# A change to a kernel

A Trainium2 kernel in Tile. Each change is traced through the code before it is run; then its result is given, and at the end why.

## The inputs

From the reference program:

~~~python
D_MODEL = 2048
BATCH = 1
SEQ = 256
DEPTH = 1
CHUNK = 64
Q_BLOCK = 128
EPS = 1e-6
SB_HEADS = 4
HEAD_DIM = 128
SB_WIDTH = SB_HEADS * HEAD_DIM
FOX_HEADS = 4
FOX_WIDTH = FOX_HEADS * HEAD_DIM
SSM_HEAD_DIM = 64
SSM_HEADS = 16
SSM_INNER = SSM_HEADS * SSM_HEAD_DIM
SSM_GROUPS = 2
SSM_STATE = 128
CONV_WIDTH = 4
SSM_CONV_DIM = SSM_INNER + 2 * SSM_GROUPS * SSM_STATE
N_BRANCH = 3
IN_PROJ_SIZES = (SB_WIDTH, SB_WIDTH, SB_WIDTH,
                 FOX_WIDTH, FOX_WIDTH, FOX_WIDTH, FOX_HEADS,
                 SSM_INNER, SSM_CONV_DIM, SSM_HEADS,
                 N_BRANCH * D_MODEL)
IN_PROJ_WIDTH = sum(IN_PROJ_SIZES)
N_EXPERTS = 16
N_EXPERT_GROUPS = 4
EXPERTS_PER_GROUP = N_EXPERTS // N_EXPERT_GROUPS
TOPK_GROUPS = 1
TOP_K = 2
D_FF_EXPERT = 1024
kernel_name = 'hybrid_sb_fox_ssd_moe_encoder'
~~~

The reference program's inputs, by name, type and shape:

~~~text
x: float32 [1, 256, 2048]
c: float32 [1, 2048]
w_ada: float32 [1, 2048, 12288]
b_ada: float32 [1, 12288]
g_norm_mix: float32 [1, 2048]
w_in: float32 [1, 2048, 11796]
b_fgate: float32 [1, 4]
g_q_fox: float32 [1, 128]
g_k_fox: float32 [1, 128]
conv_w: float32 [1, 4, 1536]
conv_b: float32 [1, 1536]
dt_bias: float32 [1, 16]
a_log: float32 [1, 16]
d_skip: float32 [1, 16]
g_ssm_norm: float32 [1, 1024]
w_branch_sb: float32 [1, 512, 2048]
w_branch_fox: float32 [1, 512, 2048]
w_branch_ssm: float32 [1, 1024, 2048]
w_out: float32 [1, 2048, 2048]
g_norm_ffn: float32 [1, 2048]
w_router: float32 [2048, 16]
b_router: float32 [16]
w_e_gate: float32 [1, 16, 2048, 1024]
w_e_up: float32 [1, 16, 2048, 1024]
w_e_down: float32 [1, 16, 1024, 2048]
~~~

## The kernel

This version passes the check below. Parts that the changes do not touch are left out, as marked.

~~~python
import math
from contextlib import ExitStack, contextmanager, nullcontext
import concourse.bass as bass
import concourse.tile as tile
from concourse import mybir
from concourse.masks import make_identity
from concourse._compat import with_exitstack
F32 = mybir.dt.float32
F32R = mybir.dt.float32r
BF16 = mybir.dt.bfloat16
U32 = mybir.dt.uint32
I32 = mybir.dt.int32
AF = mybir.ActivationFunctionType
ALU = mybir.AluOpType
AX = mybir.AxisListType
PSUM = bass.MemoryType.PSUM
DRAM = bass.MemoryType.DRAM
P = 128
D = 2048
KD = D // P
S = 256
NT = S // P
EPS = 1e-6
NH = 4
SSM_H = 16
SSM_I = 1024
CONV = 1536
NE = 16
FF = 1024
CAP = 64
C_SBQ, C_SBK, C_SBV = 0, 512, 1024
C_FXQ, C_FXK, C_FXV, C_FXF = 1536, 2048, 2560, 3072
C_Z, C_XBC, C_DT, C_GATE = 3076, 4100, 5636, 5652
SCALE = 128 ** -0.5
NEG = -1.0e30
ADA1 = 1.1
ADA2 = 0.85
NAT = 3
ROT2 = 12
GR = ((0, 4), (4, 8), (8, 16))
MODN = (2, 2, 4, 4, 4)
MODR = (1.0, 1.2)
NRAWC = 3
NRAW2 = 2
NRAWB = 1
WG0 = (2, 3, 4, 5)
NEARLY = 3
WG1 = (3, 7, 11, 15)
WD1 = (3, 7)
WG = (3, 7, 11, 15)
WD = ()
NLATE = 14
WG2 = (3, 7, 11, 15)
WD2 = (3, 7)
WT = ()
NRAW = 6
@with_exitstack
def kernel_body(
    ctx: ExitStack,
    tc: tile.TileContext,
    x, c, w_ada, b_ada, g_norm_mix, w_in, b_fgate, g_q_fox, g_k_fox, conv_w, conv_b,
    dt_bias, a_log, d_skip, g_ssm_norm, w_branch_sb, w_branch_fox, w_branch_ssm, w_out,
    g_norm_ffn, w_router, b_router, w_e_gate, w_e_up, w_e_down, out,
):
    nc = tc.nc
    act, dve, pool, pe, sp = nc.scalar, nc.vector, nc.gpsimd, nc.tensor, nc.sync
    ctx.enter_context(nc.allow_non_contiguous_dma(reason="rows of weight chunks, broadcast rows"))
    x_v = x[0].rearrange("(t p) d -> p t d", p=P)
    out_v = out[0].rearrange("(t p) d -> p t d", p=P)
    w_ada_v = w_ada[0].rearrange("(k p) n -> p k n", p=P)
    w_in_v = w_in[0].rearrange("(k p) n -> p k n", p=P)
    def open_pool(**kw):
        st = ctx.enter_context(ExitStack())
        return st, st.enter_context(tc.tile_pool(**kw))
    const = ctx.enter_context(tc.tile_pool(name="const", bufs=1, side="left"))
    wraw = ctx.enter_context(tc.tile_pool(name="wraw", bufs=NRAW, side="left"))
    wspl = ctx.enter_context(tc.tile_pool(name="wspl", bufs=3, side="left"))
# ... lines 78 to 80 left out
    ident = const.tile([P, P], F32)
    make_identity(nc, ident)
    ones = const.tile([P, P], F32)
    dve.memset(ones, 1.0)
    def tri(name, op, on, scale=1, width=P, dt=F32, pl=None):
        t = (pl or ui).tile([P, width], dt, name=name)
        pool.memset(t, on)
        pool.affine_select(out=t[:, 0:P], in_=t[:, 0:P], pattern=[[scale, P]], compare_op=op,
                           fill=0.0, base=0, channel_multiplier=-scale)
        return t
# ... lines 91 to 93 left out
    nones = ui.tile([P, P], F32)
    dve.memset(nones, -1.0)
    ogt = ui.tile([P, 2 * P], F32)
    dve.memset(ogt[:, 0:P], 1.0)
    dve.tensor_copy(ogt[:, P:2 * P], gt)
    negm = ui.tile([P, P], F32)
# ... lines 100 to 102 left out
    R_GS, R_CB, R_CW, R_GQ, R_GK = 32, 40, 52, 100, 101
    crow = pre.tile([KD, P], F32)
    sp.dma_start(out=crow, in_=c[0].rearrange("(k p) -> k p", p=P))
    rows = pre.tile([P, 2, P], F32)
    dve.memset(rows, 0.0)
    act.dma_start(out=rows[0:2 * KD, 1, :], in_=b_ada[0, 0:2 * D].rearrange("(k p) -> k p", p=P))
    act.dma_start(out=rows[2 * KD:3 * KD, 1, :], in_=g_norm_mix[0].rearrange("(k p) -> k p", p=P))
    for r0, src in ((R_GS, g_ssm_norm), (R_CB, conv_b),
                    (R_GQ, g_q_fox), (R_GK, g_k_fox)):
        n = src.shape[1] // P
        pool.dma_start(out=rows[r0:r0 + n, 0, :], in_=src[0].rearrange("(k p) -> k p", p=P))
    pool.dma_start(out=rows[R_CW:R_CW + 48, 0, :],
                  in_=conv_w[0].rearrange("w (k p) -> (w k) p", p=P))
    colt = ui.tile([P, 2, P], F32)
    cols = colt[:, 0, :]
    def bcast_row(name, src, n):
        t = const.tile([P, n], F32, name=name)
        pool.dma_start(out=t, in_=src.rearrange("(o n) -> o n", o=1).to_broadcast([P, n]))
        return t
# ... lines 122 to 126 left out
    iota = const.tile([P, 2 * CAP], F32)
    pool.iota(iota.rearrange("p (a s) -> p a s", s=CAP), pattern=[[0, 2], [1, CAP]], base=1,
              channel_multiplier=0, allow_small_or_imprecise_dtypes=True)
    ecnt = const.tile([P, NE], F32)
    pool.iota(ecnt, pattern=[[-1, NE]], base=NE, channel_multiplier=0,
              allow_small_or_imprecise_dtypes=True)
    id2 = const.tile([P, P], F32)
    for i in range(2):
        dve.tensor_tensor(id2[:, i * CAP:(i + 1) * CAP], ident[:, 0:CAP], ident[:, CAP:P], op=ALU.add)
    modT = const.tile([P, 2, KD], F32)
    badT = colt[:, 1, 0:2 * KD].rearrange("p (v k) -> p v k", k=KD)
    g1T = colt[:, 1, 2 * KD:3 * KD]
    cs = const.tile([P, KD], F32)
    scl_m = const.tile([P, KD], F32)
    dram = ctx.enter_context(tc.tile_pool(name="dram", bufs=1, space=DRAM))
    sumd = dram.tile([4, D], F32)
    rowd = dram.tile([4, D], F32)
    lately = [None] * 3
    @contextmanager
    def behind_lately():
        with tc.issue_after(lately[0].ins), tc.issue_after(lately[1].ins), tc.issue_after(lately[2].ins):
            yield
    def split_w(raw, n=1024):
        h = wspl.tile([P, 1024], F32R, name="wH")
        lately[0] = act.copy(h[:, 0:n], raw)
        l = wspl.tile([P, 1024], F32R, name="wL")
        lately[1] = dve.tensor_tensor(l[:, 0:n], raw, h[:, 0:n].bitcast(F32), op=ALU.subtract)
        return h, l
    def split_to(h, l, src):
        act.copy(h, src)
        dve.tensor_tensor(l, src, h.bitcast(F32), op=ALU.subtract)
    def rsqrt(p, name, ms, n):
        v = p.tile([P, n], F32, name=name + "_v")
        rsqrt.first = dve.tensor_scalar(v, ms, EPS, None, op0=ALU.add)
        r = p.tile([P, n], F32, name=name + "_r")
        rsqrt.root = act.activation(r, v, AF.Sqrt)
        dve.reciprocal(r, r)
        u = p.tile([P, n], F32, name=name + "_u")
        dve.tensor_tensor(u, r, r, op=ALU.mult)
        dve.tensor_tensor(u, u, v, op=ALU.mult)
        dve.tensor_scalar(u, u, -0.5, 1.5, op0=ALU.mult, op1=ALU.add)
        dve.tensor_tensor(r, r, u, op=ALU.mult)
        return r
    rot = [[wraw] * NRAW, 0]
    def raw_tile(pl=None):
        if pl is None:
            pl = rot[0][rot[1] % len(rot[0])]
            rot[1] += 1
        t = pl.tile([P, 2048], F32, name="wr")
        return t
    def load_w(view, k0, nk, c0, cn, pl=None):
        t = raw_tile(pl)
        v = t[:, 0:nk * cn].rearrange("p (k n) -> p k n", n=cn)
        sp.dma_start(out=v, in_=view[:, k0:k0 + nk, c0:c0 + cn])
        return t
    mxp, mx_pool = open_pool(name="mxp", bufs=2, space=PSUM)
# ... lines 183 to 186 left out
    def mx():
        pl = mx_pools[nmx[0] % len(mx_pools)]
        nmx[0] += 1
        t = pl.tile([P, 512], F32, name="mx")
        return t
# ... lines 192 to 194 left out
    def cols_prep(i):
        ps = mx()
        pe.transpose(ps[:, 0:P], rows[:, i, :], ident)
        dve.tensor_copy(colt[:, i, :], ps[:, 0:P])
    cols_prep(1)
    def ada_cols(c0, cn, acc, pl, behind):
        step = 1024 // cn
        nb, b0 = cn // P, c0 // P
# ... lines 203 to 230 left out
    def ada_rest():
        for v in (2, 4, 3, 5):
            for q in range(2):
                ac = ad.tile([P, 1024], F32, name="acc_r", bufs=2)
# ... lines 235 to 244 left out
                for i in range(2):
                    red = ad.tile([P, 512], F32, name="red")
# ... lines 247 to 250 left out
            mr = ad.tile([KD, 3, P], F32, name="red")
# ... lines 252 to 261 left out
    def ada_need(*vs):
        while not ada_have.issuperset(vs):
            next(ada_step.gen, 0)
    class Every:
        def __init__(self, gen):
            self.gen, self.t = gen, 0.0
        def __call__(self, n):
            self.t += n
            while self.t >= 1 and next(self.gen, 0) != 0:
                self.t -= 1
    ada_step = Every(ada_rest())
    def mm_tok(ps, xH, xL, kx, wH, wL, first, last, ts=range(NT)):
        for t in ts:
            o = ps[t] if isinstance(ps, list) else ps[:, t, :]
            a, b = xH[:, kx, t * P:(t + 1) * P], xL[:, kx, t * P:(t + 1) * P]
            pe.matmul(o, lhsT=a, rhs=wH, start=first, stop=False)
            pe.matmul(o, lhsT=a, rhs=wL, start=False, stop=False)
            lately[2] = pe.matmul(o, lhsT=b, rhs=wH, start=False, stop=last)
    def mm_ch(ps, nb, xH, xL, kx, wH, wL, first, last):
        for b in range(nb):
            o = ps[:, b, :]
            a, l = wH[:, b * P:(b + 1) * P], wL[:, b * P:(b + 1) * P]
            pe.matmul(o, lhsT=a, rhs=xH[:, kx, :], start=first and b % 2 == 0, stop=False,
                      skip_group_check=True)
            pe.matmul(o, lhsT=a, rhs=xL[:, kx, :], start=False, stop=False, skip_group_check=True)
            pe.matmul(o, lhsT=l, rhs=xH[:, kx, :], start=False, stop=last, skip_group_check=True)
    def as_mode(ps, mode):
        return ps if mode == "tok" else ps.rearrange("p t (b s) -> p (t b) s", s=S)
    def mm_part(pv, mode, raw, k0, nk, xH, xL, kfirst, klast):
        for h0 in range(0, nk, 2):
            wH, wL = split_w(raw[:, h0 * 512:(h0 + 2) * 512])
            for j in range(2):
                k = k0 + h0 + j
                a, l = wH[:, j * 512:(j + 1) * 512], wL[:, j * 512:(j + 1) * 512]
                if mode == "tok":
                    mm_tok(pv, xH, xL, k, a, l, k == kfirst, k == klast)
                else:
                    mm_ch(pv, 4, xH, xL, k, a, l, k == kfirst, k == klast)
    def mm_full(pv, mode, raw, k0, nk, xT, kfirst, klast):
        for j in range(nk):
            k = k0 + j
            w = raw[:, j * 512:(j + 1) * 512]
            if mode == "tok":
                for t in range(NT):
                    pe.matmul(pv[:, t, :], lhsT=xT[:, k, t * P:(t + 1) * P], rhs=w, start=k == kfirst,
                              stop=k == klast)
            else:
                for b in range(4):
                    pe.matmul(pv[:, b, :], lhsT=w[:, b * P:(b + 1) * P], rhs=xT[:, k, :],
                              start=k == kfirst and b % 2 == 0, stop=k == klast, skip_group_check=True)
    def dn_tile(pl):
        t = pl.tile([P, 2, 512], F32, name="dn")
        return t
    def project(view, ks, c0, mode, xH, xL, ada):
        pv = as_mode(dn_tile(dn_pool), mode)
        for k0 in range(ks[0], ks[1], 4):
            nk = min(4, ks[1] - k0)
            raw = load_w(view, k0, nk, c0, 512)
            mm_part(pv, mode, raw, k0, nk, xH, xL, ks[0], ks[1] - 1)
            ada()
        return pv
    hH = h_pool.tile([P, KD, S], F32R)
    hL = h_pool.tile([P, KD, S], F32R)
# ... lines 325 to 327 left out
    U = ui.tile([P, 12, S + 4], F32)
    z = ui.tile([P, NT, SSM_I], F32)
    pool.memset(U[:, :, 0:4], 0.0)
    fqT = fi.tile([P, NH, S], F32)
    fkT = fi.tile([P, NH, S], F32)
    fv = fi.tile([P, NT, 512], F32)
    qT = si.tile([P, NH, S], F32)
    kT = si.tile([P, NH, S], F32)
    v = si.tile([P, NT, 512], F32)
# ... lines 337 to 340 left out
    yT = pre.tile([P, KD, S], F32)
    def evac(dst, pv, g):
        if g == 0:
            act.copy(dst, pv)
        else:
            dve.tensor_tensor(dst, pv, dst, op=ALU.add)
    def modulation():
        k0 = 0
        for n in MODN:
            acc = pre.tile([P, 2, n * P], F32, name="acc", bufs=2)
# ... lines 351 to 360 left out
    xt = [araw.tile([P, D], F32, name="wr") for _ in range(NT)]
    for t in range(NT):
        sp.dma_start(out=xt[t], in_=x_v[:, t, :])
    msx = pre.tile([P, NT], F32)
# ... lines 365 to 373 left out
    for k2 in range(KD // 2):
        ps = mx()
# ... lines 376 to 384 left out
        tiles = [as_mode(dn_tile(pl), m) for pl, (_, m, _) in zip((dn_pool, dn_pool, ea_pool), set_sb)]
# ... lines 386 to 398 left out
        for pv, (_, _, dst) in zip(tiles, set_sb):
            evac(dst, pv, g)
    def other_set(g, st, ada):
        for c0, m, dst in st:
            evac(dst, project(w_in_v, GR[g], c0, m, hH, hL, ada), g)
    def proj(c0, mode, ada):
        return project(w_in_v, (0, KD), c0, mode, hH, hL, ada)
    mod_step = Every(mods)
    NG = len(GR)
# ... lines 408 to 420 left out
    def out_tiles(n, k):
        op, out_pool = open_pool(name="out" + n, bufs=1, side="right")
        outps.append(op)
        oH[n] = out_pool.tile([P, k, S], F32R, name="oH" + n)
        oL[n] = out_pool.tile([P, k, S], F32R, name="oL" + n)
    out_tiles("sb", 4)
    sbp, sb = open_pool(name="sbp", bufs=1, side="right")
    Z = sb.tile([P, NH, 384], F32)
    sp_ = sb.tile([P, NH, 384], F32)
    ls = sb.tile([P, NH, 384], F32)
    for h in range(NH):
        ps = mx()
# ... lines 433 to 440 left out
    def keep_past(t3):
        for c0 in (0, S):
            pool.affine_select(out=t3[:, :, c0:c0 + P], in_=t3[:, :, c0:c0 + P],
                               pattern=[[0, NH], [1, P]], compare_op=ALU.is_gt, fill=0.0,
                               base=0, channel_multiplier=-1)
    keep_past(Z)
    for h in range(NH):
        ps = mx()
# ... lines 449 to 454 left out
    def weighted_values(name, wT, vt):
        for h in range(NH):
            ps = mx()
            pe.matmul(ps[:, 0:S], lhsT=vt[:, 0, h * P:(h + 1) * P], rhs=wT[:, h, 0:S],
                      start=True, stop=False)
            pe.matmul(ps[:, P:S], lhsT=vt[:, 1, h * P:(h + 1) * P], rhs=wT[:, h, S:384],
                      start=False, stop=True)
            split_to(oH[name][:, h, :], oL[name][:, h, :], ps[:, 0:S])
# ... lines 463 to 474 left out
        wH, wL = split_w(wsm[:, g * 8:(g + 1) * 8, :].rearrange("p k n -> p (k n)"))
# ... lines 476 to 479 left out
    smT = fx.tile([P, S], F32)
    act.copy(smT, ps_sm[:, 0:S])
    ps = mx()
# ... lines 483 to 485 left out
    sm = ui.tile([P, NT, 20], F32)
    smx = ui.tile([P, NT, 20], F32)
    smt = ui.tile([P, NT, 20], F32)
    smu = ui.tile([P, NT, 20], F32)
# ... lines 490 to 505 left out
    lf = ui.tile([P, NT, NH], F32)
    dve.tensor_scalar(lf, sm[:, :, 0:4], -1.0, None, op0=ALU.mult)
    dt_ = sm[:, :, 4:20]
    la = ui.tile([P, NT, SSM_H], F32)
# ... lines 510 to 514 left out
    sq = fx.tile([P, NH, S], F32)
    gqs = const.tile([P, 1], F32)
    dve.tensor_scalar(gqs, cols[:, R_GQ:R_GQ + 1], SCALE, None, op0=ALU.mult)
    msq = fx.tile([P, 16], F32)
# ... lines 519 to 538 left out
    pT = fx.tile([P, NH, 384], F32)
    fst = fx.tile([P, NH, NT, 3], F32)
    rg0 = fx.tile([P, NH, P], F32)
    rg1 = fx.tile([P, NH, S], F32)
# ... lines 543 to 545 left out
    for h in range(NH):
        pr = fx.tile([P, 384], F32, name="pr", bufs=2)
        ps = mx()
# ... lines 549 to 572 left out
    for b in range(12):
        o = ss.tile([P, S], F32, name="cv", bufs=2)
# ... lines 575 to 581 left out
    xs = ss.tile([P, NT, SSM_I], F32)
    xdt = ss.tile([P, NT, SSM_I], F32)
# ... lines 584 to 594 left out
    cbm = ss.tile([P, 2, 384], F32)
    for g in range(2):
        ps = mx()
# ... lines 598 to 601 left out
    for c0 in (0, S):
# ... lines 603 to 607 left out
    for h8 in range(2):
        yp = [mx() for _ in range(NT)]
        for hh in range(8):
            h = h8 * 8 + hh
            R = ss.tile([P, 384], F32, name="R", bufs=2)
# ... lines 613 to 618 left out
            M = ss.tile([P, 384], F32, name="M", bufs=3)
# ... lines 620 to 630 left out
    msy = ss.tile([P, NT], F32)
# ... lines 632 to 636 left out
        ps = mx()
# ... lines 638 to 654 left out
    def m_tile(shape, dt):
        t = mt_pool.tile(shape, dt, name="m", bufs=4)
        return t
# ... lines 658 to 660 left out
    for n in range(4):
        merged = mg.tile([P, NT, 512], F32)
        for i, (name, wb, kb) in enumerate(branches):
            ps = proj(C_GATE + i * D + n * 512, "tok", lambda: ada_step(ADA2))
            sg = mg.tile([P, NT, 512], F32, name="sg")
            act.activation(sg, ps, AF.Sigmoid)
            ps = project(wb[0].rearrange("(k p) n -> p k n", p=P), (0, kb), n * 512, "tok",
                         oH[name], oL[name], lambda: ada_step(ADA2))
            if i == 0:
                dve.tensor_tensor(merged, ps, sg, op=ALU.mult)
            else:
                if i == 1:
                    dve.tensor_tensor(sg, ps, sg, op=ALU.mult)
                else:
                    for t in range(NT):
                        dve.scalar_tensor_tensor(sg[:, t, :], ps[:, t, :], ry[:, t:t + 1], sg[:, t, :],
                                                 op0=ALU.mult, op1=ALU.mult)
                dve.tensor_tensor(merged, merged, sg, op=ALU.add)
        if n == 0:
            rot[0] = [wraw] * NRAW + [wrawb] * NRAWB
        for b2 in range(2):
# ... lines 682 to 686 left out
            k = n * 4 + b2 * 2
            pv = ps.rearrange("p (k s) -> p k s", s=S)
            split_to(mH[k // 8][:, k % 8:k % 8 + 2, :], mL[k // 8][:, k % 8:k % 8 + 2, :], pv)
    mgp.close()
    for op in reversed(outps):
# ... lines 692 to 698 left out
    x2 = x2_pool.tile([P, NT, D], F32)
    fnp, fn = open_pool(name="fnp", bufs=2, side="right")
    def row_bcast(dst, v, c0, c1):
        pool.dma_start(out=dst, in_=rowd[v:v + 1, c0:c1].to_broadcast([P, c1 - c0]))
    v2 = fn.tile([P, NT, D], F32, bufs=1)
    sh3 = constb.tile([P, 256], BF16)
    sel3 = constb.tile([P, 8, CAP], BF16)
    pool.memset(sh3, 0.0)
    pool.memset(sel3, 0.0)
    for q in range(3):
        pool.affine_select(out=sel3, in_=sel3, pattern=[[-1, 8], [0, CAP]], compare_op=ALU.not_equal,
                           fill=1.0, base=-32 * q, channel_multiplier=1)
    def shift_prep():
        sh = fn.tile([P, 256], F32, name="tmp")
        pt = fn.tile([P, 256], BF16, name="tmp")
        pool.memset(sh, 0.0)
        for q in range(3):
            pool.dma_start(out=sh[32 * q:32 * q + 8, :], in_=rowd[1].rearrange("(k c) -> k c", c=256))
        for q in range(3):
            act.copy(pt, sh)
            act.copy(sh3[32 * q:32 * q + 32, :], pt[32 * q:32 * q + 32, :])
            if q < 2:
                dve.tensor_tensor(sh, sh, pt, op=ALU.subtract)
    shsc = fn.tile([P, 2, KD], F32, bufs=1)
    wr = fn.tile([P, KD, NE], F32, bufs=1)
    act.dma_start(out=wr, in_=w_router.rearrange("(k p) e -> p k e", p=P))
    def router_prep():
        mr = fn.tile([KD, 2, P], F32, name="prep", bufs=1)
        for i in range(2):
            pool.dma_start(out=mr[:, i, :], in_=rowd[1 + i].rearrange("(k p) -> k p", p=P))
        ps = mx()
# ... lines 730 to 735 left out
        ps = mx()
# ... lines 737 to 739 left out
        col = fn.tile([NE, P], F32, name="prep", bufs=1)
        dve.tensor_copy(col, ps[0:NE, 0:1].to_broadcast([NE, P]))
        ps = mx()
        pe.transpose(ps[:, 0:NE], col, ident[0:NE, 0:NE])
        dve.tensor_copy(shr, ps[:, 0:NE])
    wrA = fn.tile([P, KD, NE], F32, bufs=1)
    shr = fn.tile([P, NE], F32, bufs=1)
    wg_v = w_e_gate[0].rearrange("e (k p j) n -> e p k j n", p=P, j=2)
    wu_v = w_e_up[0].rearrange("e (k p j) n -> e p k j n", p=P, j=2)
    wd_v = w_e_down[0].rearrange("e (k j p) n -> e p k j n", p=P, j=2)
    late = []
    def load_e(view, j=2):
        t = raw_tile()
        sp.dma_start(out=t.rearrange("p (j n) -> p j n", j=j), in_=view)
        return t
    w_out_v = w_out[0].rearrange("(k p) n -> p k n", p=P)
    mss = fn.tile([P, NT, 4], F32, bufs=1)
    le_b = tri("le_b", ALU.is_ge, 1.0, width=2 * P, dt=BF16, pl=constb)
    warm = fn.tile([P, 1], F32, bufs=1)
    dve.memset(warm, 1.0)
    lgp = mx()
    for n in range(4):
        c0, c1 = n * 512, (n + 1) * 512
        gch = fn.tile([P, 2, 512], F32, bufs=1)
        row_bcast(gch[:, 0, :], 0, c0, c1)
        row_bcast(gch[:, 1, :], 2, c0, c1)
        ps = dn_tile(dn_pool)
        ps = [ps[:, 0, :], mx() if n == 3 else ps[:, 1, :]]
        for k0 in range(0, KD, 4):
            raw = load_w(w_out_v, k0, 4, c0, 512)
            if k0 + 4 < KD:
                i = k0 // 8
                mm_part(ps, "tok", raw, k0 % 8, 4, mH[i], mL[i], -8 * i, KD - 1 - 8 * i)
            else:
                ws = [split_w(raw[:, i * 1024:(i + 1) * 1024]) for i in range(2)]
                for t in range(NT):
                    for k in range(k0, KD):
                        j = (k - k0) % 2 * 512
                        wH, wL = [w[:, j:j + 512] for w in ws[(k - k0) // 2]]
                        mm_tok(ps, mH[1], mL[1], k - 8, wH, wL, False, k == KD - 1, (t,))
            if k0 == 4:
                sp.dma_start(out=x2[:, :, c0:c1], in_=x_v[:, :, c0:c1])
            if n == 0 and k0 == ROT2:
                rot[0] = [wraw] * NRAW + [wrawb] * NRAWB + [wrawc] * NRAWC + [wraw2] * NRAW2
        if n == 0:
            with behind_lately():
                router_prep()
                shift_prep()
        if n == 3:
            act.activation(warm, warm, AF.Sqrt)
        def scale_part():
            for t in range(NT):
                dve.tensor_tensor(v2[:, t, c0:c1], x2[:, t, c0:c1], gch[:, 1, :], op=ALU.mult)
        x2T = fn.tile([P, 4, S], F32, bufs=1)
        for t in range(NT):
            xc = x2[:, t, c0:c1]
            tmp = fn.tile([P, 512], F32)
            dve.tensor_tensor(tmp, ps[t], gch[:, 0, :], op=ALU.mult)
            summed = dve.tensor_tensor(xc, xc, tmp, op=ALU.add)
            if n == 3:
                if t == 0:
                    early, parts0 = load_e(wg_v[0][:, 0]), []
                with tc.issue_after(summed.ins):
                    parts0.append(split_w(early[:, t * 1024:(t + 1) * 1024]))
            pst = mx()
            for b in range(4):
                pe.transpose(pst[:, b * P:(b + 1) * P], xc[:, b * P:(b + 1) * P], ident)
            act.activation(tmp, xc, AF.Square, scale=D ** -0.5, accum_out=mss[:, t, n:n + 1])
            cp = dve.tensor_copy if n == 3 and t == 1 else act.copy
            cp(x2T[:, :, t * P:(t + 1) * P], pst.rearrange("p (k s) -> p k s", s=P))
            for b in range(4):
                k = n * 4 + b
                pe.matmul(lgp[0:NE, t * P:(t + 1) * P], lhsT=wrA[:, k, :], rhs=x2T[:, b, t * P:(t + 1) * P],
                          start=k == 0 and t == 0, stop=k == KD - 1, skip_group_check=True)
        if n < 3:
            scale_part()
    ms2 = fn.tile([P, NT], F32)
    dve.tensor_reduce(ms2, mss, axis=AX.X, op=ALU.add)
    r2 = rsqrt(fn, "r2", ms2, NT)
    with tc.issue_after(rsqrt.root.ins):
        act.activation(warm, warm, AF.Sigmoid)
    h2 = [m_tile([P, NT, D], BF16) for _ in range(3)]
    def h2_part(n, ts=range(NT)):
        cl = slice(n * 512, (n + 1) * 512)
        for t in ts:
            u, rt = v2[:, t, cl], r2[:, t:t + 1]
            act.activation(h2[0][:, t, cl], u, AF.Copy, scale=rt)
            dve.scalar_tensor_tensor(u, u, rt, h2[0][:, t, cl], op0=ALU.mult, op1=ALU.subtract)
            act.copy(h2[1][:, t, cl], u)
            dve.tensor_tensor(h2[2][:, t, cl], u, h2[1][:, t, cl], op=ALU.subtract)
    def b3(a, n):
        return a.rearrange("p (o n) -> p o n", o=1).to_broadcast([P, NT, n])
    def small(name, *shape, dt=F32, pl=fn):
        t = pl.tile([P] + list(shape), dt, name=name, bufs=1)
        return t
    lgs = fn.tile([NE, S], F32, name="tmp")
# ... lines 836 to 841 left out
    for t in range(NT):
        dve.scalar_tensor_tensor(aff[:, t, :], lg[:, t, :], r2[:, t:t + 1], shr, op0=ALU.mult,
                                 op1=ALU.add)
    sigm = act.activation(aff, aff, AF.Sigmoid)
    sel = small("sel", NT, NE)
    dve.tensor_tensor(sel, aff, b3(brt_b, NE), op=ALU.add)
# ... lines 848 to 854 left out
    def per_t(fn_):
        for t in range(NT):
            i = fn_(t)
        return i
    m4, o4 = small("m4", NT, 2), small("o4", NT, 4)
    dve.tensor_reduce(m4[:, :, 0], gs, axis=AX.X, op=ALU.max)
    per_t(lambda t: dve.scalar_tensor_tensor(o4[:, t, :], gs[:, t, :], m4[:, t, 0:1], ecnt[:, 0:4],
                                             op0=ALU.is_equal, op1=ALU.mult))
    dve.tensor_reduce(m4[:, :, 1], o4, axis=AX.X, op=ALU.max)
    per_t(lambda t: dve.tensor_scalar(o4[:, t, :], o4[:, t, :], m4[:, t, 1:2], NEG, op0=ALU.is_lt,
                                      op1=ALU.mult))
    sel4 = sel.rearrange("p t (g i) -> p (t g) i", i=4)
# ... lines 867 to 870 left out
    asg = small("asg", NT, NE, dt=BF16)
    per_t(lambda t: dve.max(out=m8[:, t, :], in_=sel[:, t, :]))
    per_t(lambda t: dve.tensor_scalar(sc[:, t, :], sel[:, t, :], m8[:, t, 1:2], 2.0 * NE, op0=ALU.is_gt,
                                      op1=ALU.mult))
    per_t(lambda t: dve.scalar_tensor_tensor(sd[:, t, :], sel[:, t, :], m8[:, t, 1:2], ecnt,
                                             op0=ALU.is_ge, op1=ALU.mult))
    dve.tensor_tensor(sc, sc, sd, op=ALU.add)
    per_t(lambda t: dve.max(out=m8[:, t, :], in_=sc[:, t, :]))
    chosen = per_t(lambda t: dve.tensor_scalar(asg[:, t, :], sc[:, t, :], m8[:, t, 1:2], None,
                                               op0=ALU.is_ge))
    rkp = mx()
# ... lines 882 to 885 left out
    pe.matmul(rk[:, 1, :], lhsT=le_b[:, P:2 * P], rhs=asg[:, 0, :], start=False, stop=True)
    rank = small("rank", NT, NE, pl=constb)
    dve.tensor_tensor(rank, rk, asg, op=ALU.mult)
    def one_hot(rke):
        O = constb.tile([P, NT, CAP], BF16, name="O", bufs=2)
        dve.tensor_tensor(O, iota[:, 0:CAP].rearrange("p (o s) -> p o s", o=1).to_broadcast([P, NT, CAP]),
                          rke.to_broadcast([P, NT, CAP]), op=ALU.is_equal)
        return O
    O0 = one_hot(rank[:, :, 0:1])
    with tc.issue_after(chosen.ins), tc.issue_after(sigm.ins):
        h2_part(0)
    cmb = small("cmb", NT, NE, pl=constb)
    dve.tensor_tensor(cmb, asg, aff, op=ALU.mult)
    wsum = small("wsum", NT)
    dve.tensor_reduce(wsum, cmb, axis=AX.X, op=ALU.add)
    dve.reciprocal(wsum, wsum)
    dve.tensor_tensor(cmb, cmb, wsum.rearrange("p (t o) -> p t o", o=1).to_broadcast([P, NT, NE]),
                      op=ALU.mult)
    cnp = mx()
# ... lines 905 to 908 left out
    dve.tensor_copy(cn, cnp[:, 0:NE])
    dve.tensor_scalar(xr_f[:, 0:NE], cn, float(CAP), None, op0=ALU.is_gt)
    for q in (2, 3):
        dve.scalar_tensor_tensor(xr_f[:, 0:NE], cn, float(q * CAP), xr_f[:, 0:NE], op0=ALU.is_gt,
                                 op1=ALU.add)
    dve.tensor_reduce(xr_f[:, NE:NE + 1], xr_f[:, 0:NE], axis=AX.X, op=ALU.max)
# ... lines 915 to 920 left out
    def mx2():
        t = mx_pool.tile([P, 512], F32, name="mx")
        return t
    moep, moe = open_pool(name="moep", bufs=2, side="right")
    def ring():
        t = ring_pool.tile([P, 2, 512], F32, name="ring")
        return t
    def gather(O, X, kg=8):
        for g in range(KD // kg):
            yield
            ps = mx2()
            for kk in range(kg):
                k2, j = divmod(g * kg + kk, 2)
                o = ps[:, kk * CAP:(kk + 1) * CAP]
                pe.matmul(o, lhsT=sh3[:, j:256:2], rhs=sel3[:, k2, :], start=True, stop=False)
                i = 0
                for t in range(NT):
                    for part in h2:
                        pe.matmul(o, lhsT=part[:, t, k2 * 256 + j:(k2 + 1) * 256:2], rhs=O[:, t, :],
                                  start=False, stop=i == 5)
                        i += 1
            pv = ps[:, 0:kg * CAP].rearrange("p (k s) -> p k s", s=CAP)
            xk = X(g * kg, kg)
            split_to(xk[:, :, 0:CAP], xk[:, :, CAP:P], pv)
    def rows_of(*tiles):
        def rows(k, n=1):
            t, k = (tiles[0], k) if len(tiles) == 1 else (tiles[k // 8], k % 8)
            return t[:, k:k + n, :]
        return rows
    def x_tile():
        hs = []
        for _ in range(2):
            X = moe.tile([P, 8, P], F32R, name="X", bufs=3)
            hs.append(X)
        return rows_of(*hs)
    def scatter(rke, cme):
        OC = moe.tile([P, NT, P], F32, name="OC", bufs=1)
        for t in range(NT):
            dve.tensor_scalar(OC[:, t, :], iota, rke[:, t, :], cme[:, t, :],
                              op0=ALU.is_equal, op1=ALU.mult)
        ps = mx2()
        for t in range(NT):
            pe.transpose(ps[:, t * P:(t + 1) * P], OC[:, t, :], ident)
        OT = moe.tile([P, S], F32, name="OT", bufs=4)
        act.copy(OT, ps[:, 0:S])
        return OT
    def whole_g(e):
        return WG1 if e < NEARLY else WG if e < NLATE else WG2
    def whole_d(e):
        return WD1 if e < NEARLY else WD if e < NLATE else WD2
    def unit(lhs, view, nk2, whole=(), before=None):
        acc = ring()
        for k2 in range(nk2):
            raw = early if before and k2 == 0 else load_e(view(k2))
            if before:
                if k2 in (2, 4, 6):
                    with tc.issue_after(chosen.ins), tc.issue_after(sigm.ins):
                        if k2 == 6:
                            scale_part()
                        h2_part(k2 // 2)
                next(before, 0)
            for j in range(2):
                k = k2 * 2 + j
                if k in whole:
                    for cc in range(2):
                        c0 = j * 1024 + cc * 512
                        pe.matmul(acc[:, cc, :], lhsT=lhs(k)[:, 0, :].bitcast(F32), rhs=raw[:, c0:c0 + 512],
                                  start=k == 0, stop=k == 2 * nk2 - 1)
                    continue
                with tc.issue_after(chosen.ins) if before else nullcontext():
                    wH, wL = parts0[j] if before and k2 == 0 else split_w(raw[:, j * 1024:(j + 1) * 1024])
                for cc in range(2):
                    for i, w in enumerate((wH, wL)):
                        pe.matmul(acc[:, cc, :], lhsT=lhs(k)[:, 0, :], rhs=w[:, cc * 512:(cc + 1) * 512],
                                  start=k == 0 and i == 0, stop=k == 2 * nk2 - 1 and i == 1)
        return acc
    def hidden(raw):
        pss = []
        for g in range(2):
            ps = mx2()
            for b in range(4):
                pe.matmul(ps[:, b * P:(b + 1) * P], lhsT=raw[:, (4 * g + b) * P:(4 * g + b + 1) * P], rhs=id2,
                          start=True, stop=True)
            pss.append(ps.rearrange("p (k s) -> p k s", s=P)[:, :, 0:CAP])
        return pss
    def gate_unit(wg, X, whole, before=None):
        acc = unit(X, lambda k2: wg[:, k2], 8, whole, before)
        raw = moe.tile([P, 1024], F32, name="graw", bufs=1)
        act.copy(raw, acc.rearrange("p a b -> p (a b)"))
        sg = moe.tile([P, 8, CAP], F32, name="sgt")
        for g, ps in enumerate(hidden(raw)):
            act.activation(sg[:, 4 * g:4 * g + 4, :], ps, AF.Silu)
        return sg
    def up_unit(wu, X, sg, whole):
        acc = unit(X, lambda k2: wu[:, k2], 8, whole)
        raw = moe.tile([P, 1024], F32, name="graw", bufs=1)
        act.copy(raw, acc.rearrange("p a b -> p (a b)"))
        A = moe.tile([P, 8, P], F32R, name="A")
        for g, ps in enumerate(hidden(raw)):
            sv = sg[:, 4 * g:4 * g + 4, :]
            dve.tensor_tensor(sv, ps, sv, op=ALU.mult)
        split_to(A[:, :, 0:CAP], A[:, :, CAP:P], sg)
        return A
    def down_unit(wd, A, odd, whole=()):
        ys = []
        if odd:
            yo = m_tile([P, D], F32)
        for hf in range(2):
            acc = unit(rows_of(A), lambda k2: wd[:, k2, :, hf * 1024:(hf + 1) * 1024], 4, whole)
            if odd:
                y = yo[:, hf * 1024:(hf + 1) * 1024]
            else:
                y = late[0].tile([P, 1024], F32, name="Y", bufs=2)
            dve.tensor_tensor(y, acc.rearrange("p a b -> p (a b)"), late[1][:, hf * 1024:(hf + 1) * 1024],
                              op=ALU.mult)
            ys.append(y)
        return ys
    def combine(es):
        for hf in range(2):
            for t in range(NT):
                for cc in range(2):
                    ps = mx2()
                    for i, (OT, ys) in enumerate(es):
                        pe.matmul(ps, lhsT=OT[:, t * P:(t + 1) * P],
                                  rhs=ys[hf][:, cc * 512:(cc + 1) * 512],
                                  start=i == 0, stop=i == len(es) - 1)
                    c0 = hf * 1024 + cc * 512
                    ya = x2[:, t, c0:c0 + 512]
                    dve.tensor_tensor(ya, ps, ya, op=ALU.add)
    state, sgs, done = {}, {}, []
    def start(e):
        rke = rank[:, :, e:e + 1]
        if e == 0:
            X = rows_of(m_tile([P, KD, P], F32R))
            parts = gather(O0, X, 2)
            next(parts)
            sgs[e] = gate_unit(wg_v[e], X, WG0, parts)
        else:
            X = x_tile()
            list(gather(one_hot(rke), X))
            sgs[e] = gate_unit(wg_v[e], X, whole_g(e))
        state[e] = X, scatter(rke, cmb[:, :, e:e + 1])
    start(0)
    def up(e):
        return up_unit(wu_v[e], state[e][0], sgs[e], whole_g(e))
    for e in range(NE - 1):
        A, OT = up(e), state[e][1]
        start(e + 1)
        if e == 0:
            rot[0] = [wraw] * NRAW + [wrawb] * NRAWB + [wrawc] * NRAWC
            wr2p.close()
            latep, lt = open_pool(name="latep", bufs=1, side="left")
            late.append(lt)
            late.append(lt.tile([P, D], F32, name="gfB"))
            row_bcast(late[1], 3, 0, D)
        if e == NE - 2:
            A_last = up(NE - 1)
        done.append((OT, down_unit(wd_v[e], A, e % 2, whole_d(e))))
        if len(done) == 2:
            combine(done)
            done = []
    A, OT = A_last, state[NE - 1][1]
    y_last = m_tile([P, D], F32)
    wl_v = w_e_down[0, NE - 1].rearrange("(b p) n -> p b n", p=P)
    for n in range(4):
        cl = slice(n * 512, (n + 1) * 512)
        acc = ring()
        for b0 in (0, 4):
            raw = load_e(wl_v[:, b0:b0 + 4, cl], 4)
            for hf in range(2):
                both = [b0 + hf * 2 + j for j in range(2)]
                part = raw[:, hf * 1024:(hf + 1) * 1024]
                if both[1] in WT:
                    for j, b in enumerate(both):
                        pe.matmul(acc[:, 0, :], lhsT=A[:, b, :].bitcast(F32), rhs=part[:, j * 512:(j + 1) * 512],
                                  start=b == 0, stop=b == 7)
                    continue
                ws = split_w(part)
                for j, b in enumerate(both):
                    for i, w in enumerate(ws):
                        pe.matmul(acc[:, 0, :], lhsT=A[:, b, :], rhs=w[:, j * 512:(j + 1) * 512],
                                  start=b == 0 and i == 0, stop=b == 7 and i == 1)
        y = y_last[:, cl]
        dve.tensor_tensor(y, acc[:, 0, :], late[1][:, cl], op=ALU.mult)
        OTp, yp = done[0]
        pss = [mx2() for _ in range(NT)]
        for i, (o, yy) in enumerate(((OTp, yp[n // 2][:, n % 2 * 512:(n % 2 + 1) * 512]), (OT, y))):
            for t in range(NT):
                pe.matmul(pss[t], lhsT=o[:, t * P:(t + 1) * P], rhs=yy, start=i == 0, stop=i == 1)
        for t in range(NT):
            dve.tensor_tensor(x2[:, t, cl], pss[t], x2[:, t, cl], op=ALU.add)
            sp.dma_start(out=out_v[:, t, cl], in_=x2[:, t, cl])
    with tc.If(nc.values_load(xr_i[0:1, NE:NE + 1], min_val=0, max_val=3) > 0):
        with tc.For_i(0, NE) as ev:
            nr = nc.values_load(xr_i[0:1, bass.ds(ev, 1)], min_val=0, max_val=3)
            rke = moe.tile([P, NT, 1], F32, bufs=1)
            cme = moe.tile([P, NT, 1], F32, bufs=1)
            dve.tensor_copy(rke, rank[:, :, bass.ds(ev, 1)])
            dve.tensor_copy(cme, cmb[:, :, bass.ds(ev, 1)])
            with tc.For_i(0, nr):
                dve.tensor_scalar(rke, rke, -float(CAP), None, op0=ALU.add)
                X, OT = x_tile(), scatter(rke, cme)
                list(gather(one_hot(rke), X))
                A = up_unit(wu_v[bass.ds(ev, 1)][0], X, gate_unit(wg_v[bass.ds(ev, 1)][0], X, ()), ())
                combine([(OT, down_unit(wd_v[bass.ds(ev, 1)][0], A, True))])
        sp.dma_start(out=out_v, in_=x2)
_INS = ["x", "c", "w_ada", "b_ada", "g_norm_mix", "w_in", "b_fgate", "g_q_fox", "g_k_fox", "conv_w",
        "conv_b", "dt_bias", "a_log", "d_skip", "g_ssm_norm", "w_branch_sb", "w_branch_fox",
        "w_branch_ssm", "w_out", "g_norm_ffn", "w_router", "b_router", "w_e_gate", "w_e_up",
        "w_e_down"]
def kernel(**inputs):
    import numpy as _np
# ... lines 1133 to 1137 left out
    for name in _INS:
        a = _np.ascontiguousarray(inputs[name])
        arrays[f"in_{name}_dram"] = a
        args.append(nc.dram_tensor(f"in_{name}_dram", a.shape, mybir.dt.from_np(a.dtype),
                                   kind="ExternalInput").ap())
    args.append(nc.dram_tensor("out_0_dram", (1, S, D), F32, kind="ExternalOutput").ap())
    with _tile.TileContext(nc) as tc:
        kernel_body(tc, *args)
    r = _run(nc, [arrays], core_ids=[0])
    return r.results[0]["out_0_dram"]
~~~

## The check

Each version is built for the chip and then run in the instruction-level simulator with its race detector on. The run must end, and the outputs must be finite and agree with the reference within bounds. A version can fail by a data race, a semaphore race, a deadlock, NaN or inf, wrong values, a read of memory that it has not written, or a refusal by the build. The simulator fills memory that was never written with NaN and refuses most reads of bytes that still belong to an earlier tile. Tile gives a tile its slot at its first write; tiles of one tag take their slots in the order in which the code first writes them, while other ready work may be reordered; a deadlock over slots is found when the kernel is built.

## Change 1, to the kernel above

~~~diff
--- before.py
+++ after.py
@@ -43,16 +43,6 @@
 NRAWC = 3
 NRAW2 = 2
 NRAWB = 1
-WG0 = (2, 3, 4, 5)
-NEARLY = 3
-WG1 = (3, 7, 11, 15)
-WD1 = (3, 7)
-WG = (3, 7, 11, 15)
-WD = ()
-NLATE = 14
-WG2 = (3, 7, 11, 15)
-WD2 = (3, 7)
-WT = ()
 NRAW = 6
 @with_exitstack
 def kernel_body(
@@ -796,11 +786,6 @@
             tmp = fn.tile([P, 512], F32)
             dve.tensor_tensor(tmp, ps[t], gch[:, 0, :], op=ALU.mult)
             summed = dve.tensor_tensor(xc, xc, tmp, op=ALU.add)
-            if n == 3:
-                if t == 0:
-                    early, parts0 = load_e(wg_v[0][:, 0]), []
-                with tc.issue_after(summed.ins):
-                    parts0.append(split_w(early[:, t * 1024:(t + 1) * 1024]))
             pst = mx()
             for b in range(4):
                 pe.transpose(pst[:, b * P:(b + 1) * P], xc[:, b * P:(b + 1) * P], ident)
@@ -939,20 +924,10 @@
                         pe.matmul(o, lhsT=part[:, t, k2 * 256 + j:(k2 + 1) * 256:2], rhs=O[:, t, :],
                                   start=False, stop=i == 5)
                         i += 1
-            pv = ps[:, 0:kg * CAP].rearrange("p (k s) -> p k s", s=CAP)
-            xk = X(g * kg, kg)
-            split_to(xk[:, :, 0:CAP], xk[:, :, CAP:P], pv)
-    def rows_of(*tiles):
-        def rows(k, n=1):
-            t, k = (tiles[0], k) if len(tiles) == 1 else (tiles[k // 8], k % 8)
-            return t[:, k:k + n, :]
-        return rows
+            act.copy(X[:, g * kg:(g + 1) * kg, :], ps[:, 0:kg * CAP].rearrange("p (k s) -> p k s", s=CAP))
     def x_tile():
-        hs = []
-        for _ in range(2):
-            X = moe.tile([P, 8, P], F32R, name="X", bufs=3)
-            hs.append(X)
-        return rows_of(*hs)
+        X = moe.tile([P, KD, CAP], F32, name="X", bufs=3)
+        return X
     def scatter(rke, cme):
         OC = moe.tile([P, NT, P], F32, name="OC", bufs=1)
         for t in range(NT):
@@ -964,69 +939,52 @@
         OT = moe.tile([P, S], F32, name="OT", bufs=4)
         act.copy(OT, ps[:, 0:S])
         return OT
-    def whole_g(e):
-        return WG1 if e < NEARLY else WG if e < NLATE else WG2
-    def whole_d(e):
-        return WD1 if e < NEARLY else WD if e < NLATE else WD2
-    def unit(lhs, view, nk2, whole=(), before=None):
+    todo = []
+    def between():
+        if todo:
+            todo.pop(0)()
+    def pair(acc, cc, lhs, k, rhs, last):
+        for j in range(2):
+            pe.matmul(acc[j * CAP:(j + 1) * CAP, cc, :], lhsT=lhs[:, k + j, :], rhs=rhs[j],
+                      start=k == 0, stop=k == last)
+    def unit(lhs, view, nk2):
         acc = ring()
         for k2 in range(nk2):
-            raw = early if before and k2 == 0 else load_e(view(k2))
-            if before:
-                if k2 in (2, 4, 6):
-                    with tc.issue_after(chosen.ins), tc.issue_after(sigm.ins):
-                        if k2 == 6:
-                            scale_part()
-                        h2_part(k2 // 2)
-                next(before, 0)
-            for j in range(2):
-                k = k2 * 2 + j
-                if k in whole:
-                    for cc in range(2):
-                        c0 = j * 1024 + cc * 512
-                        pe.matmul(acc[:, cc, :], lhsT=lhs(k)[:, 0, :].bitcast(F32), rhs=raw[:, c0:c0 + 512],
-                                  start=k == 0, stop=k == 2 * nk2 - 1)
-                    continue
-                with tc.issue_after(chosen.ins) if before else nullcontext():
-                    wH, wL = parts0[j] if before and k2 == 0 else split_w(raw[:, j * 1024:(j + 1) * 1024])
-                for cc in range(2):
-                    for i, w in enumerate((wH, wL)):
-                        pe.matmul(acc[:, cc, :], lhsT=lhs(k)[:, 0, :], rhs=w[:, cc * 512:(cc + 1) * 512],
-                                  start=k == 0 and i == 0, stop=k == 2 * nk2 - 1 and i == 1)
+            raw = load_e(view(k2))
+            for cc in range(2):
+                pair(acc, cc, lhs, 2 * k2, [raw[:, j * 1024 + cc * 512:j * 1024 + (cc + 1) * 512]
+                                            for j in range(2)], 2 * nk2 - 2)
+            between()
         return acc
-    def hidden(raw):
-        pss = []
-        for g in range(2):
+    def hidden(acc):
+        raw = moe.tile([P, 1024], F32, name="graw", bufs=2)
+        act.copy(raw, acc.rearrange("p a b -> p (a b)"))
+        def rest():
             ps = mx2()
-            for b in range(4):
-                pe.matmul(ps[:, b * P:(b + 1) * P], lhsT=raw[:, (4 * g + b) * P:(4 * g + b + 1) * P], rhs=id2,
+            for b in range(8):
+                pe.matmul(ps[:, b * CAP:(b + 1) * CAP], lhsT=raw[:, b * P:(b + 1) * P], rhs=id2[:, 0:CAP],
                           start=True, stop=True)
-            pss.append(ps.rearrange("p (k s) -> p k s", s=P)[:, :, 0:CAP])
-        return pss
-    def gate_unit(wg, X, whole, before=None):
-        acc = unit(X, lambda k2: wg[:, k2], 8, whole, before)
-        raw = moe.tile([P, 1024], F32, name="graw", bufs=1)
-        act.copy(raw, acc.rearrange("p a b -> p (a b)"))
+            return ps.rearrange("p (k s) -> p k s", s=CAP)
+        return rest
+    def gate_unit(wg, X):
+        rest = hidden(unit(X, lambda k2: wg[:, k2], 8))
         sg = moe.tile([P, 8, CAP], F32, name="sgt")
-        for g, ps in enumerate(hidden(raw)):
-            act.activation(sg[:, 4 * g:4 * g + 4, :], ps, AF.Silu)
+        todo.insert(0, lambda: act.activation(sg, rest(), AF.Silu))
         return sg
-    def up_unit(wu, X, sg, whole):
-        acc = unit(X, lambda k2: wu[:, k2], 8, whole)
-        raw = moe.tile([P, 1024], F32, name="graw", bufs=1)
-        act.copy(raw, acc.rearrange("p a b -> p (a b)"))
-        A = moe.tile([P, 8, P], F32R, name="A")
-        for g, ps in enumerate(hidden(raw)):
-            sv = sg[:, 4 * g:4 * g + 4, :]
-            dve.tensor_tensor(sv, ps, sv, op=ALU.mult)
-        split_to(A[:, :, 0:CAP], A[:, :, CAP:P], sg)
+    def up_unit(wu, X, sg):
+        rest = hidden(unit(X, lambda k2: wu[:, k2], 8))
+        A = moe.tile([P, 8, CAP], F32, name="A")
+        todo.insert(0, lambda: dve.tensor_tensor(A, rest(), sg, op=ALU.mult))
         return A
-    def down_unit(wd, A, odd, whole=()):
+    def flush():
+        while todo:
+            between()
+    def down_unit(wd, A, odd):
         ys = []
         if odd:
             yo = m_tile([P, D], F32)
         for hf in range(2):
-            acc = unit(rows_of(A), lambda k2: wd[:, k2, :, hf * 1024:(hf + 1) * 1024], 4, whole)
+            acc = unit(A, lambda k2: wd[:, k2, :, hf * 1024:(hf + 1) * 1024], 4)
             if odd:
                 y = yo[:, hf * 1024:(hf + 1) * 1024]
             else:
@@ -1036,36 +994,50 @@
             ys.append(y)
         return ys
     def combine(es):
+        def part(hf, t, cc):
+            ps = mx2()
+            for i, (OT, ys) in enumerate(es):
+                pe.matmul(ps, lhsT=OT[:, t * P:(t + 1) * P], rhs=ys[hf][:, cc * 512:(cc + 1) * 512],
+                          start=i == 0, stop=i == len(es) - 1)
+            c0 = hf * 1024 + cc * 512
+            ya = x2[:, t, c0:c0 + 512]
+            dve.tensor_tensor(ya, ps, ya, op=ALU.add)
         for hf in range(2):
             for t in range(NT):
                 for cc in range(2):
-                    ps = mx2()
-                    for i, (OT, ys) in enumerate(es):
-                        pe.matmul(ps, lhsT=OT[:, t * P:(t + 1) * P],
-                                  rhs=ys[hf][:, cc * 512:(cc + 1) * 512],
-                                  start=i == 0, stop=i == len(es) - 1)
-                    c0 = hf * 1024 + cc * 512
-                    ya = x2[:, t, c0:c0 + 512]
-                    dve.tensor_tensor(ya, ps, ya, op=ALU.add)
-    state, sgs, done = {}, {}, []
-    def start(e):
+                    todo.append(lambda hf=hf, t=t, cc=cc: part(hf, t, cc))
+    state, done = {}, []
+    def prepare(e):
         rke = rank[:, :, e:e + 1]
-        if e == 0:
-            X = rows_of(m_tile([P, KD, P], F32R))
-            parts = gather(O0, X, 2)
-            next(parts)
-            sgs[e] = gate_unit(wg_v[e], X, WG0, parts)
-        else:
-            X = x_tile()
-            list(gather(one_hot(rke), X))
-            sgs[e] = gate_unit(wg_v[e], X, whole_g(e))
-        state[e] = X, scatter(rke, cmb[:, :, e:e + 1])
-    start(0)
-    def up(e):
-        return up_unit(wu_v[e], state[e][0], sgs[e], whole_g(e))
+        X = x_tile()
+        state[e] = [X, None]
+        parts = gather(one_hot(rke), X)
+        next(parts)
+        todo.append(lambda: next(parts, 0))
+        todo.append(lambda: next(parts, 0))
+        def weights():
+            state[e][1] = scatter(rke, cmb[:, :, e:e + 1])
+        todo.append(weights)
+    X0 = x_tile()
+    state[0] = [X0, None]
+    parts = gather(O0, X0, 4)
+    next(parts)
+    next(parts)
+    for n in range(1, 4):
+        with tc.issue_after(chosen.ins), tc.issue_after(sigm.ins):
+            if n == 3:
+                scale_part()
+            h2_part(n)
+        todo.append(lambda: next(parts, 0))
+    todo.insert(1, lambda: None)
+    def weights0():
+        state[0][1] = scatter(rank[:, :, 0:1], cmb[:, :, 0:1])
+    todo.append(weights0)
+    sg = gate_unit(wg_v[0], X0)
     for e in range(NE - 1):
-        A, OT = up(e), state[e][1]
-        start(e + 1)
+        prepare(e + 1)
+        A = up_unit(wu_v[e], state[e][0], sg)
+        sg = gate_unit(wg_v[e + 1], state[e + 1][0])
         if e == 0:
             rot[0] = [wraw] * NRAW + [wrawb] * NRAWB + [wrawc] * NRAWC
             wr2p.close()
@@ -1074,11 +1046,13 @@
             late.append(lt.tile([P, D], F32, name="gfB"))
             row_bcast(late[1], 3, 0, D)
         if e == NE - 2:
-            A_last = up(NE - 1)
-        done.append((OT, down_unit(wd_v[e], A, e % 2, whole_d(e))))
+            A_last = up_unit(wu_v[NE - 1], state[NE - 1][0], sg)
+        ys = down_unit(wd_v[e], A, e % 2)
+        done.append((state[e][1], ys))
         if len(done) == 2:
             combine(done)
             done = []
+    flush()
     A, OT = A_last, state[NE - 1][1]
     y_last = m_tile([P, D], F32)
     wl_v = w_e_down[0, NE - 1].rearrange("(b p) n -> p b n", p=P)
@@ -1087,19 +1061,8 @@
         acc = ring()
         for b0 in (0, 4):
             raw = load_e(wl_v[:, b0:b0 + 4, cl], 4)
-            for hf in range(2):
-                both = [b0 + hf * 2 + j for j in range(2)]
-                part = raw[:, hf * 1024:(hf + 1) * 1024]
-                if both[1] in WT:
-                    for j, b in enumerate(both):
-                        pe.matmul(acc[:, 0, :], lhsT=A[:, b, :].bitcast(F32), rhs=part[:, j * 512:(j + 1) * 512],
-                                  start=b == 0, stop=b == 7)
-                    continue
-                ws = split_w(part)
-                for j, b in enumerate(both):
-                    for i, w in enumerate(ws):
-                        pe.matmul(acc[:, 0, :], lhsT=A[:, b, :], rhs=w[:, j * 512:(j + 1) * 512],
-                                  start=b == 0 and i == 0, stop=b == 7 and i == 1)
+            for b in (0, 2):
+                pair(acc, 0, A, b0 + b, [raw[:, (b + j) * 512:(b + j + 1) * 512] for j in range(2)], 6)
         y = y_last[:, cl]
         dve.tensor_tensor(y, acc[:, 0, :], late[1][:, cl], op=ALU.mult)
         OTp, yp = done[0]
@@ -1121,8 +1084,12 @@
                 dve.tensor_scalar(rke, rke, -float(CAP), None, op0=ALU.add)
                 X, OT = x_tile(), scatter(rke, cme)
                 list(gather(one_hot(rke), X))
-                A = up_unit(wu_v[bass.ds(ev, 1)][0], X, gate_unit(wg_v[bass.ds(ev, 1)][0], X, ()), ())
+                sg = gate_unit(wg_v[bass.ds(ev, 1)][0], X)
+                flush()
+                A = up_unit(wu_v[bass.ds(ev, 1)][0], X, sg)
+                flush()
                 combine([(OT, down_unit(wd_v[bass.ds(ev, 1)][0], A, True))])
+                flush()
         sp.dma_start(out=out_v, in_=x2)
 _INS = ["x", "c", "w_ada", "b_ada", "g_norm_mix", "w_in", "b_fgate", "g_q_fox", "g_k_fox", "conv_w",
         "conv_b", "dt_bias", "a_log", "d_skip", "g_ssm_norm", "w_branch_sb", "w_branch_fox",
~~~

### Trace

1. The diff, in its order.
 - Constants `WG0`…`WT` go.
 - The output-projection loop loses `early`/`parts0`, which is one `wr` load and two `split_w` calls.
 - `gather` writes `X` by one `act.copy`. `rows_of` goes. Tag `X` becomes `[P, KD, CAP]` F32, bufs 3.
 - A `todo` list with `between()` is new. `pair` writes `acc` partitions 0–63 and 64–127. `unit` pops one entry per `k2`.
 - `hidden` copies to `graw` (bufs 2) and returns a deferred `rest`. `gate_unit` and `up_unit` put their last step at the front of `todo`. Tag `A` becomes `[P, 8, CAP]` F32.
 - `combine` becomes eight deferred `part`s. `start` becomes `prepare`, with the gather and the scatter deferred.
 - Expert 0 gets its own preamble. The expert loop is reordered, with a `flush()` after it.
 - The tail uses `pair`. The overflow loop calls `flush()` after each unit.

2. Names removed. `early`, `parts0`, `rows_of`, `whole_g`, `WG*`, `WT` and `up` have no printed reader left. `late` is still filled at `e == 0`, before `down_unit(0)`. `scale_part` takes `c0`, `c1` and `gch` from the body. In the printed lines nothing at body level reassigns `c0`/`c1` after the `n == 3` pass, so it still scales columns 1536–2047. The new loop `for n in range(1, 4)` changes `n` only, and `scale_part` does not use `n`.

3. Arithmetic of `pair`. Even k goes to `acc[0:64]` and odd k to `acc[64:128]`, each with `start=k == 0`. Does one half's start clear the other half's bits? The Trainium skill's PSUM page gives the zero region as the bank times the quadrants written. Partitions 0–63 and 64–127 are different quadrants, so each half clears only itself. Each `cc` is 512 fp32 values, one bank. The output starts at partition 64, a legal column tile. The last even k is `2 * nk2 - 2` = 14, and stop falls there for both j.

4. Folding of the halves. `id2[p, s]` is `ident[p, s] + ident[p, 64 + s]`, so `rhs=id2[:, 0:CAP]` sums rows s and 64+s. Eight outputs of 64 columns fill one bank, and each is a single matmul that needs no accumulation. For the down projection `iota` repeats 1..64 twice, so `OT` carries the same weights in both halves and `combine` adds them. The values are right whenever the inputs are.

5. Space in `moep`. `X` is 16·64·4 = 4096 bytes with bufs 3, against 8·128·4 = 4096 with bufs 3 before. `A` falls from 4096 to 2048 at bufs 2, which saves 4096. `graw` grows from 1 to 2 slots of 4096. The net is zero bytes. Tag `m` loses one user, the old expert-0 `X`.

6. The expert-0 preamble. `gather` has `yield` at the top of its loop body, before `ps = mx2()`. The first `next(parts)` therefore gathers nothing, and the second gathers group 0 (chunks 0–3 with `kg=4`). `todo` then becomes [g1, g2, g3], then [g1, None, g2, g3] after `insert(1, …)`, then w0 at the end. `gate_unit(0)` runs:
 - k2=0 reads chunks 0,1 and pops g1 (chunks 4–7).
 - k2=1 reads 2,3 and pops None.
 - k2=2 reads 4,5 and pops g2 (8–11).
 - k2=3 reads 6,7 and pops g3 (12–15).
 - k2=4 reads 8,9 and pops w0.
 Every chunk is written before it is read. At the end `todo` = [silu0].

7. Loop e=0. `prepare(1)` calls `next(parts)` once, which only reaches the first `yield`, then appends three entries: [silu0, p, p, w]. `up_unit(0)` pops eight times and empties the list: the two p entries gather chunks 0–7 and 8–15 of X1. It leaves [mult0]. `gate_unit(1)` reads X1, complete, and pops mult0, leaving [silu1]. `down_unit(0)` reads A0, written by mult0, and pops silu1. `todo` is empty, and `done` has one entry.

8. Loop e=1. `prepare(2)` gives [p, p, w]. `up_unit(1)` pops all three and leaves [mult1]. `gate_unit(2)` reads X2, which is complete, and leaves [silu2]. `down_unit(1)` has 2·4 = 8 pops and takes silu2. Now `len(done) == 2`, so `combine(done)` appends 2·2·2 = 8 parts. `todo` = [c0…c7].

9. Loop e=2. `prepare(3)` makes a fresh `X = x_tile()` and appends behind the parts: [c0…c7, p, p, w]. Do the gather entries run before `gate_unit(3)` reads X3?
 - `up_unit(2)` calls `unit(..., 8)`, and `between()` runs once per `k2`, `todo.pop(0)()`. Eight pops take exactly c0…c7. What remains is [p, p, w].
 - `todo.insert(0, …)` then gives [mult2, p, p, w].
 - `gate_unit(3)` enters `unit`. At k2=0 `pair` emits matmuls with `lhsT=lhs[:, 0, :]` and `lhs[:, 1, :]` of X3. No `act.copy` into X3 has been emitted. Only after those matmuls does `between()` pop mult2.
 - k2=1 reads chunks 2 and 3, still unwritten. Then p gathers chunks 0–7.
 - k2=2 reads 4 and 5, which are written by now. Then p gathers 8–15.
 So chunks 0–3 of X3 are read by matmuls that stand in the code before the only writes to them.

10. Could something else save it? Is the first `next(parts)` in `prepare` enough? No: it stops at the `yield` before any matmul. Could Tile move the copy ahead of the reads? Dependencies follow code order, so the later copy is a write after those reads and must stay behind them. Could old bytes of the `X` slot stand in? X3 is a new tile of the tag, so what lies there belongs to X0 or an earlier holder, which the simulator refuses. No `flush()` lies between `combine` and the next `gate_unit` in the loop.

11. Does it recur? For e=4, after the combine of experts 2 and 3, the same state [c0…c7, p, p, w] meets eight pops again, so X5 is hit too, and likewise every even e from 2 to 14. The fault depends on no data.

12. Remaining places. `state[e][1]` is filled before `done.append`: w for expert 3 is popped inside `gate_unit(3)`. In the last trip, the `flush()` after the loop runs all parts before `y_last`. A_last's deferred product is popped in `down_unit(14)` or in that flush, ahead of the tail. The overflow loop uses `list(gather(...))` and `flush()` after each unit, so its order holds.

13. Weighing. Nothing earlier in the code fails on the printed lines: PSUM regions, shapes, space and the first two experts close. The certain fault is step 9, a matmul reading an X tile before any write to it. A slot is assigned at a tile's first write, so a read ahead of it could also show as a build complaint or a cycle over the slot, but its nature is a read of unwritten or foreign bytes. The forecast is failure in that class.

Verdict before the run: it reads memory that it has not written, or goes out of bounds (chance of passing: 4 in 100).

### Result

The version read memory that it had not written, or went out of bounds.

~~~text
RuntimeError: Attempt to read data for sbuf tensor X_7479 (id: 992) accessed memory that's potentially conflicting with
  - X_6647 (line 929, id: 911)
~~~

## Trying a fix

Step 9 found this fault: `X_7479` is an `X` tile read before its gather, and `X_6647`, made at line 929 in `x_tile`, is the earlier tile of that tag. The repair must put the entries of `prepare` ahead of queued `combine` parts, within the eight pops.

~~~diff
--- before.py
+++ after.py
@@ -1014,9 +1014,7 @@
         parts = gather(one_hot(rke), X)
         next(parts)
-        todo.append(lambda: next(parts, 0))
-        todo.append(lambda: next(parts, 0))
         def weights():
             state[e][1] = scatter(rke, cmb[:, :, e:e + 1])
-        todo.append(weights)
+        todo[0:0] = [lambda: next(parts, 0), lambda: next(parts, 0), weights]
     X0 = x_tile()
     state[0] = [X0, None]
~~~

At e=2 `up_unit` now pops both gathers, the scatter and c0 to c4; `gate_unit` then pops the product and c5 to c7, before `down_unit` reuses the `Y` slots. At e=0 `silu0` becomes the fourth pop, still ahead of its product. The new risk is `OT`: experts 2 to 5 are live together, exactly its four slots. Faults that the simulator had not reached remain the main doubt; a pass is expected. Chance of passing: 85 in 100.

The patched version passed the check.

The pass bears out that popping the gathers first cures the read; the patched version was not run on a chip. The forecast's "must" was too wide: in a repair by the order of `todo`, of the entries of `prepare`, only the first gather had to move ahead, since change 1 already popped the second gather and the scatter of expert 3 in time, inside `gate_unit(3)`. It is the moved scatter that brings four `OT` tiles live at once. The order of pops and the `OT` slot count in the forecast are recounted, not shown by the run. Deferral stays. `silu0` moves from the first pop to the fourth, and three parts of each queued combine move into `gate_unit`. The preamble and the overflow loop are left as they were.

## Why change 1 failed

A deferred write protects a read only if its entry is popped before the read is emitted, since dependencies follow code order. The message names such a read, of an `X` tile on bytes that an earlier `X` tile held; that the tile is X3 comes from the recount. Before the change, `list(gather(one_hot(rke), X))` finished before `gate_unit`. A chip would be harmed too (not run): the same instruction order would multiply another expert's leftover rows.

The trace in hindsight. Step 9 decided it; steps 8, 10 and 11 hold. Step 3's 14 is the last even k of the gate and up units only; in `down_unit` and the tail it is 6.

Step 12 is false where it says the `flush()` "runs all parts before `y_last`". The last eight parts come from the combine at e=13, and `up_unit(14)` pops all eight. `silu15` goes in `up_unit(15)` and the last product in `down_unit(14)`, so the flush finds `todo` empty. In the patched version the last parts go in `up_unit(14)` and `gate_unit(15)`, and the flush is empty again.

The result settles step 13's doubt about a build complaint: the version built, and the simulator refused the read. The deciding step rested on no left-out line.

To carry over. When work is deferred to a shared list that a loop drains a fixed number of entries at a time, count entries against pops in every trip, above all after a burst is appended, and check that every producer is popped before its first consumer is emitted.
